# A change to a kernel

A Trainium2 kernel in raw Bass. Each change is traced through the code before it is run; then its result is given, and at the end why.

## The inputs

From the reference program:

~~~python
D_MODEL = 1024
BATCH = 1
SEQ = 512
DEPTH = 1
MIX_WIDTH = D_MODEL
POOL_WIDTH = D_MODEL // 4
POOL_WINDOWS = (2, 4, 8, 16)
POOL_GROUP = POOL_WIDTH // len(POOL_WINDOWS)
HEAD_DIM = 64
ATTN_WIDTH = MIX_WIDTH - POOL_WIDTH
N_HEADS = ATTN_WIDTH // HEAD_DIM
DILATED_CONFIGS = ((128, 1), (512, 4), (2048, 16))
BLOCK = 128
ROPE_THETA = 10000.0
IN_WIDTH = POOL_WIDTH + 3 * ATTN_WIDTH
_FF_RAW = -(-8 * D_MODEL // 3)
D_FF = ((_FF_RAW + 255) // 256) * 256
EPS = 1e-6
DEPTH_2 = 2
CHUNK = 64
N_MIXERS = 2
RET_HEADS = 4
RET_QK_DIM = 256
RET_V_DIM = 512
RET_IN = 2 * RET_HEADS * RET_QK_DIM + 2 * RET_HEADS * RET_V_DIM
SB_HEADS = 16
SB_HEAD_DIM = D_MODEL // SB_HEADS
SB_QBLOCK = 128
FFN_HIDDEN = -(-(8 * D_MODEL) // (3 * 256)) * 256
N_RET = (DEPTH_2 + 1) // 2
N_SB = DEPTH_2 // 2
_drawn_inputs = setup_inputs
def setup_inputs(seed=0):
    out = dict(first_inputs(seed))
    for name, value in second_inputs(seed + 1).items():
        if name != "x":
            out[name + "_2"] = value
    return out
def setup_inputs(seed=0):
    import zlib
    import numpy as np
    out = dict(_drawn_inputs(seed))
    spreads = {}
    factors = {'mix_norm_2': 3.348,
     'ffn_norm_2': 4.622,
     'ret_out_norm_2': 7.667,
     'sb_q_norm_2': 99.496,
     'sb_k_norm_2': 99.315}
    for name, (base, spread) in spreads.items():
        noise = np.random.default_rng([zlib.crc32(name.encode()), seed]).standard_normal(out[name].shape)
        drawn = base * np.exp(spread * noise) if base else spread * noise
        out[name] = __import__('jax').numpy.asarray(drawn.astype(out[name].dtype))
    for name, factor in factors.items():
        out[name] = (out[name] * factor).astype(out[name].dtype)
    return out
~~~

## The kernel

This version passes the check below. Parts that the changes do not touch are left out, as marked.

~~~python
from contextlib import ExitStack
import numpy as np
import concourse.bass as bass
from concourse import mybir
P = 128
T = 512
D = 1024
DC = D // P
# ... lines 9 to 18 stand in the diff
PAIRS3 = 8
TB = T // P
# ... lines 21 to 25 left out
LOG_EXP = "natural_log_exp_and_others"
U_POOL = 0
# ... lines 28 to 43 stand in the diff
G_MIX1, G_POST1, G_FFN1, G_POSTF1, G_MIX2, G_FFN2, G_MIX3, G_FFN3 = (DC * n for n in range(8))
G_POOL = 8 * DC
# ... lines 46 to 57 left out
class Unit:
    def __init__(self, first, i=0, step=0):
        assert step % 2 == 0
        self.s = first % 2
        self.m = i * (step // 2) + first // 2 if step else first // 2
        self.first = first
    def __add__(self, n):
        u = Unit(self.first + n)
        u.m = self.m + ((self.first + n) // 2 - self.first // 2)
        return u
    @property
    def index(self):
        return self.m * 2 + self.s
# ... lines 71 to 73 left out
    def at(self, index, per, but=0):
# ... lines 75 to 84 left out
def build(nc, ins, out_t):
    ctx = ExitStack()
    with ctx:
# ... lines 88 to 96 left out
        X = sb("X", [P, DC, T])
        HH = sb("HH", [P, DC, T], F32R)
        HL = sb("HL", [P, DC, T], F32R)
        RAW = [sb(f"RAW{s}", [P, HALF, P]) for s in range(2)]
        WH = [sb(f"WH{s}", [P, HALF, P], F32R) for s in range(2)]
# ... lines 102 to 120 left out
        TB22, _, SUMS7, _, _, _, TSUM = scratch([
# ... lines 122 to 157 left out
        _, QL, KL, SL, VL = scratch([
            ("UP_TO_QT2", [P, 35 * T]), ("QL", [P, RET_QT, T], F32R), ("KL", [P, RET_QT, T], F32R),
            ("SL", [P, WIDE], F32R), ("VL", [P, TB, T], F32R)])
        _, VH, _, QH, KH = scratch([
            ("HEADS_0_TO_2_H", [P, 12 * T]), ("VH", [P, TB, T], F32R), ("HEADS_0_TO_2_L", [P, 12 * T]),
            ("QH", [P, RET_QT, T], F32R), ("KH", [P, RET_QT, T], F32R)])
        SQ4, = scratch([("SQ4", [P, DC, T])])
# ... lines 165 to 175 left out
        U_LAST = U_OUT3 + 2
# ... lines 177 to 188 left out
        B = [ctx.enter_context(nc.psum_tensor(f"B{n}", [P, T], F32)) for n in range(8)]
        s_raw = [sem(f"raw_landed{s}") for s in range(2)]
        s_hi = sem("weights_hi")
        s_lo = sem("weights_lo")
# ... lines 193 to 203 left out
        s_sq_used = sem("square_added")
# ... lines 205 to 227 left out
        s_gate = sem("gate_scaled")
        s_silu = sem("silu_done")
        s_up = sem("up_scaled")
        s_hidden = sem("hidden_done")
        t_landed_1 = sem("seven_gate_blocks_landed")
        t_landed_2 = sem("seven_up_blocks_landed")
        t_b22 = sem("seven_input_block_scaled")
# ... lines 235 to 242 left out
        t_bank = sem("seven_bank_read")
        t_kept = sem("seven_partial_kept")
# ... lines 245 to 254 left out
        def gain(base, c):
            return GAINS[:, bass.ds(c + base, 1)]
        def wait_unit(eng, u):
            eng.wait_ge(s_unit, u.index + 1)
        def split_hi(act, u, chunks):
            if not chunks:
                return
            raw, wh, _ = place(u, chunks)
            act.wait_ge(s_raw[u.s], u.m * 16 + 16)
            if isinstance(u.m, int) and u.index in OWN:
                act.wait_ge(s_unit, OWN_FREE[u.index])
            elif not (isinstance(u.m, int) and u.index < 2):
                act.wait_ge(s_hi_used, u.index + 1 - back(u))
            if isinstance(u.m, int) and u.index == 4:
                act.wait_ge(s_lo, 3)
            act.copy(wh, raw).then_inc(s_hi, 1)
        def use_unit(pe, u, bank, chunks, xh, xl, k0=0, start=True, stop=True, before=None):
            if before is not None:
                start_unit(pe, u, bank, chunks, xh, xl, before, k0, start)
                finish_unit(pe, u, bank, chunks, xh, xl, before, k0, stop)
                return
            high_part(pe, u, bank, chunks, xh, xl, k0, start)
            low_part(pe, u, bank, chunks, xh, k0, stop)
# ... lines 278 to 293 left out
        def start_unit(pe, u, bank, chunks, xh, xl, before, k0=0, start=True):
# ... lines 295 to 305 left out
        def some_chunks(pe, u, bank, which, xh, xl, before, weights=None):
# ... lines 307 to 315 left out
        def finish_unit(pe, u, bank, chunks, xh, xl, before, k0=0, stop=True, weights=None):
# ... lines 317 to 322 left out
        FIRST, SECOND = slice(0, T // 2), slice(T // 2, T)
        Q1, Q2, Q7, Q6, Q5, Q3, Q4 = (slice(4 * n, 4 * n + 4) for n in range(7))
        Q12 = slice(0, 8)
        T1, T2, T3, T4 = (slice(4 * n, 4 * n + 4) for n in range(4))
# ... lines 327 to 420 left out
        def _(sp):
# ... lines 422 to 482 left out
            for c in range(DC - 1):
                sp.wait_ge(s_taken, 8 * 5 + c + 1)
                sp.dma_start(out_t[:, c, :], X[:, c, :]).then_inc(s_out, 16)
            sp.wait_ge(s_taken, 8 * 5 + DC)
            sp.dma_start(out_t[:, DC - 1, SECOND], X[:, DC - 1, SECOND]).then_inc(s_out, 16)
            sp.wait_ge(s_out, 16 * DC + 16)
        @block.gpsimd
        def _(pool):
            def split_lo(u, chunks):
# ... lines 492 to 495 left out
                pool.tensor_tensor(wl, raw, wh.bitcast(F32), ALU.subtract).then_inc(s_lo, 1)
            pool.memset(RB[:], 0.0).then_inc(s_warm, 1)
            pool.memset(UP[:], 0.0).then_inc(a_zero, 1)
# ... lines 499 to 508 stand in the diff
                    first += count
                    pool.wait_ge(s_lo, first)
# ... lines 511 to 519 left out
                if first in (U_OUT1 + 6, U_DOWN1 + 14, U_RET):
                    for n in range(count):
                        if first + n < U_RET + 4 and first == U_RET:
                            continue
                        if first + n == U_RET + 4:
                            pool.wait_ge(s_sq_used, 8 * 4 + 8)
                            pool.wait_ge(s_lo, Unit(U_RET + 4).index)
# ... lines 527 to 547 left out
        def _(pe):
# ... lines 549 to 609 left out
            def first_units_after_post(u0, which, n, mean):
# ... lines 611 to 625 left out
                for c in range(DC - 2):
                    chunk(c, SECOND if c < BY_HALVES else slice(0, T), lambda: pe.wait_ge(s_h_hi, 8 * which + c + 1),
# ... lines 628 to 635 left out
                for bank, wh, _ in units:
                    pe.matmul(bank[:], wh[:, DC - 1, :], HH[:, DC - 1, :], start=False, stop=False)
                    pe.matmul(bank[:], wh[:, DC - 1, :], HL[:, DC - 1, :], start=False, stop=False).then_inc(s_hi_used, 1)
                for bank, _, wl in units:
# ... lines 640 to 653 stand in the diff
                    use_unit(pe, Unit(u0 + 3), B[5][:], DC, HH, HL)
                    high_part(pe, Unit(u0 + 4), B[0][:], DC, HH, HL, halfway=lambda: mean_of_sum(n), at=5)
                    low_part(pe, Unit(u0 + 4), B[0][:], DC, HH)
# ... lines 657 to 670 stand in the diff
                    for c in range(4):
                        wh, wl = SH7[:, form.start + c, :], SL7[:, form.start + c, :]
# ... lines 673 to 676 left out
                        mm = pe.matmul(bank, wl, xh[:, rows.start + c, cols], start=False, stop=(c == 3),
                                       skip_group_check=True)
# ... lines 679 to 685 stand in the diff
                    pe.wait_ge(t_bank, i * 4 + (bank0 + 3))
                    product(Q1, HH, HL, upper, FIRST, a, start=True)
                    product(Q2, HH, HL, lower, FIRST, b, start=True)
# ... lines 689 to 711 stand in the diff
                    pair(i)
            def last_output(o, u0, chunks, xh, xl):
# ... lines 714 to 718 left out
                pe.wait_ge(s_lo, u.index + 1)
# ... lines 720 to 875 left out
            def first_unit(u, bank):
                for c in range(DC + 2):
                    if c in (0, 4):
                        pe.wait_ge(*((s_first_hi, 1) if c == 0 else (s_hi, u.index + 1)))
                    if c in (2, 6):
                        pe.wait_ge(*((s_first_lo, 1) if c == 2 else (s_lo, u.index + 1)))
                    if c >= 2:
                        mm = pe.matmul(bank, WL[u.s][:, c - 2, :], HH[:, c - 2, :], start=False, stop=(c == DC + 1))
                    if c < DC:
                        pe.wait_ge(s_h, c + 1)
                        pe.matmul(bank, WH[u.s][:, c, :], HH[:, c, :], start=(c == 0), stop=False)
                        hi = pe.matmul(bank, WH[u.s][:, c, :], HL[:, c, :], start=False, stop=False)
                        if c == DC - 1:
                            hi.then_inc(s_hi_used, 1)
# ... lines 890 to 898 left out
            attn_stage(None, PAIRS1 - 1)
# ... lines 900 to 906 stand in the diff
                    pe.wait_ge(r_acc, h * 3 + 3)
# ... lines 908 to 1050 left out
                    head_mean(RET_H - 1)
                pe.wait_ge(s_m, M_BASE[2] + k + 1)
# ... lines 1053 to 1059 stand in the diff
            def some_out(b, which):
                if 0 in which:
# ... lines 1062 to 1066 left out
            def third_hi(which):
                for c in which:
                    if c == 0:
                        pe.wait_ge(b_zs, 8 * PAIRS3 - 3)
                        pe.wait_ge(s_hi, U_LAST + 1)
# ... lines 1072 to 1074 left out
            def third_lo(which):
                pe.wait_ge(s_lo, U_LAST + 1)
# ... lines 1077 to 1208 left out
                stick_stage((i * 2 + 3, i + 1), 1, i * 2 + 2, 0)
            stick_stage(None, None, PAIRS3 - 1, 1)
# ... lines 1211 to 1217 stand in the diff
            EPSC = GAINS[:, G_EPS:G_EPS + 1]
            def square(n, c, b, src):
# ... lines 1220 to 1222 left out
            def input_hi(c, g):
                act.activation(HH[:, c, :], X[:, c, :], ACT.Copy, scale=gain(g, c)).then_inc(s_h_hi, 1)
# ... lines 1225 to 1227 left out
            def root(n):
                act.wait_ge(s_mean, MEANS[n])
# ... lines 1230 to 1240 stand in the diff
                    if first is not None:
                        split_hi(act, first, chunks)
                    silu(i)
                    if between is not None:
# ... lines 1245 to 1254 stand in the diff
                        act.copy(TH[:, form, :], TSUM[:, form, :]).then_inc(t_input_hi, 1)
                    for c in range(4):
                        mm = act.activation(TH[:, c, :], TSUM[:, c, :], ACT.Copy, scale=gain(g_ffn, c))
                    mm.then_inc(t_input_hi, 1)
                def load(group):
                    act.dma_start(LANDED_1, blocks[group * 2]).then_inc(t_landed_1, 16)
                    act.dma_start(R[:], blocks[group * 2 + 1]).then_inc(t_landed_2, 16)
                def weight_hi(form, src):
                    act.copy(SH7[:, form, :], src).then_inc(t_hi, 1)
                def singles_hi(i):
                    act.wait_ge(t_landed_1, i * 16 + 16 * (group0 + 1))
                    weight_hi(Q12, LANDED_1)
                def sum_7_hi(i):
                    act.wait_ge(t_sum, i * 4 + (4 * group0 + 1))
                    weight_hi(Q7, SUMS7[:, Q7, :])
                def sum_6_hi(i):
                    act.wait_ge(t_sum, i * 4 + (4 * group0 + 2))
                    weight_hi(Q6, SUMS7[:, Q6, :])
                def sum_5_hi(i):
                    act.wait_ge(t_sum, i * 4 + (4 * group0 + 4))
                    weight_hi(Q5, SUMS7[:, Q5, :])
                def sum_3_hi(i):
                    act.wait_ge(t_sum, i * 4 + (4 * group0 + 3))
                    weight_hi(Q3, S3[:])
                def single_4_hi(i):
                    act.wait_ge(t_landed_2, i * 16 + 16 * (group0 + 1))
                    weight_hi(Q4, A22)
                def products_done(i, n):
                    act.wait_ge(t_product, i * 7 + (7 * group0 + n))
                def seven(i, produce=True):
                    ahead = i + 1
                    act.wait_ge(t_lo, i * 6 + (6 * group0 + 3))
                    if produce:
                        act.dma_start(R[:], blocks[i * 2 + (2 * group0 + 3)]).then_inc(t_landed_2, 16)
                    products_done(i, 2)
                    act.copy(GS[:, FIRST], B[5][:, FIRST]).then_inc(t_second, 1)
                    if produce:
# ... lines 1292 to 1303 stand in the diff
                        sum_5_hi(ahead)
                    split_hi(act, Unit(u0 + 2 * PRO + 3, i, 2), DC)
# ... lines 1306 to 1312 stand in the diff
                        single_4_hi(ahead)
                def hidden_hi(t):
# ... lines 1315 to 1339 stand in the diff
                products_done(NS - 1, 7)
                some_hidden(range(0, 5))
                pair(NC - 2, DC, between=lambda: some_hidden(range(5, 9)))
# ... lines 1343 to 1345 left out
            def outputs(o, n, u0, per, chunks, chunks_after, gain_next=None, begun=False):
                def two(i, after, begun=False, ahead=False):
                    for b in range(2):
                        c = i * 2 + b
                        splits = range(per)
                        if begun and per == 2 and b == 0:
                            splits = (1,)
                        elif begun and per == 1:
                            splits = (1,)
                        elif ahead:
                            splits = (1,) if b == 0 else ()
# ... lines 1357 to 1518 left out
            attn_stage(None, PAIRS1 - 1)
            outputs_post(0, 1, U_OUT1, 1, DC, G_POST1, (U_FFN1, U_FFN1 + 1), (U_FFN1 + 2,))
# ... lines 1521 to 1530 stand in the diff
            act.dma_start(SN2[:], ins["sin2"]).then_inc(r_tab, 16)
            split_hi(act, Unit(U_RET + 4), DC)
            split_hi(act, Unit(U_RET + 5), DC)
            sum_hi(4)
            root(4)
            def ret_tail(h, splits, after_first=None):
# ... lines 1537 to 1541 left out
                act.activation(ACC[:], B[7][:], ACT.Ln, bias=EPSC, scale=D / (RET_VT * P)).then_inc(r_root, 1)
                act.wait_ge(r_root, h + 1)
                act.activation(ACC[:], ACC[:], ACT.Exp, scale=-0.5).then_inc(r_ro, 1)
# ... lines 1545 to 1551 left out
            def ret_head(h):
# ... lines 1553 to 1572 left out
                def silu(d):
                    act.wait_ge(r_g, h * RET_VT + d + 1)
                    act.activation(SG2[:, d, :], (TA if d % 2 == 0 else TC)[:], ACT.Silu).then_inc(r_sg, 1)
# ... lines 1576 to 1624 left out
            def stick_stage(j, jp, a, ap):
# ... lines 1626 to 1657 left out
                def weights(h):
                    hd = a * 2 + h
                    if j is None:
                        for n, (_, _, at, w) in enumerate(LATER_PIECES[h]):
                            act.wait_ge(b_arg, hd * 3 + n + 1)
                            ins_ = act.activation(LG[:, h, at:at + w], LG[:, h, at:at + w], ACT.Exp)
                        ins_.then_inc(b_w, 1)
                        return
                    act.wait_ge(b_arg, hd * 3 + 3)
                    act.activation(LG[:, h, :], LG[:, h, :], ACT.Exp).then_inc(b_w, 1)
# ... lines 1668 to 1750 left out
            act.dma_start(out_t[:, DC - 1, FIRST], X[:, DC - 1, FIRST]).then_inc(s_out, 16)
        @block.vector
        def _(dve):
# ... lines 1754 to 1762 left out
            def input_lo(which, c, g):
                dve.wait_ge(s_h_hi, c + (8 * which + 1))
                dve.scalar_tensor_tensor(out=HL[:, c, :], in0=X[:, c, :], scalar=gain(g, c),
                                         in1=HH[:, c, :].bitcast(F32), op0=ALU.mult,
                                         op1=ALU.subtract).then_inc(s_h, 1)
            def rnorm(n):
# ... lines 1769 to 1801 stand in the diff
                        dve.scalar_tensor_tensor(out=t4[:, c, :], in0=X[:, 4 + c, FIRST], scalar=gain(g_ffn, 4 + c),
                                                 in1=t2[:, c, :], op0=ALU.mult, op1=ALU.add).then_inc(t_input, 1)
                def input_sums_lo():
                    for n, form in enumerate((T3, T2, T4)):
                        dve.wait_ge(t_input_hi, 4 * f + n + 1)
                        dve.tensor_tensor(TL[:, form, :], TSUM[:, form, :], TH[:, form, :].bitcast(F32),
                                          ALU.subtract).then_inc(t_input_lo, 1)
                    dve.wait_ge(t_input_hi, 4 * f + 4)
                    for c in range(4):
                        mm = dve.scalar_tensor_tensor(out=TL[:, c, :], in0=TSUM[:, c, :],
                                                      scalar=gain(g_ffn, c), in1=TH[:, c, :].bitcast(F32),
                                                      op0=ALU.mult, op1=ALU.subtract)
                    mm.then_inc(t_input_lo, 1)
                s7, s6, s5 = (SUMS7[:, form, :] for form in (Q7, Q6, Q5))
                def sum_7(i):
                    dve.wait_ge(t_landed_1, i * 16 + 16 * (group0 + 1))
                    dve.wait_ge(t_landed_2, i * 16 + 16 * (group0 + 1))
                    dve.tensor_tensor(s7, A11, A21, ALU.add).then_inc(t_sum, 1)
                def sum_6(i):
                    dve.wait_ge(t_sum, i * 4 + (4 * group0 + 1))
                    dve.tensor_tensor(s6, s7, A22, ALU.add).then_inc(t_sum, 1)
                def sum_3(i):
                    dve.wait_ge(t_sum, i * 4 + (4 * group0 + 2))
                    dve.tensor_tensor(S3[:], s6, A12, ALU.add).then_inc(t_sum, 1)
                def minus_sum_5():
                    dve.scalar_tensor_tensor(out=s5, in0=A21, scalar=-1.0, in1=A22, op0=ALU.mult,
                                             op1=ALU.subtract).then_inc(t_sum, 1)
                def lo(i, n, form, x):
                    dve.wait_ge(t_hi, i * 6 + (6 * group0 + n))
                    dve.tensor_tensor(SL7[:, form, :], x, SH7[:, form, :].bitcast(F32),
                                      ALU.subtract).then_inc(t_lo, 1)
                def low_singles(i):
                    dve.wait_ge(t_sum, i * 4 + (4 * group0 + 3))
                    lo(i, 1, Q12, LANDED_1)
                def products_done(i, n):
                    dve.wait_ge(t_product, i * 7 + (7 * group0 + n))
                a, c_ = B[4][:, FIRST], B[6][:, FIRST]
                def weights(u):
                    dve.wait_ge(s_hi, u.index + 1)
                    dve.wait_ge(s_unit, u.index - 1)
                    raw, wh, wl = place(u)
                    dve.tensor_tensor(wl, raw, wh.bitcast(F32), ALU.subtract).then_inc(s_lo, 1)
                def seven(i, produce=True):
                    ahead = i + 1
                    lo(i, 6, Q4, A22)
                    lo(i, 5, Q3, S3[:])
                    up_and_hidden(i + (PRO - 1), B[1][:])
                    dve.wait_ge(t_second, i + (group0 + 1))
# ... lines 1850 to 1856 stand in the diff
                    if produce:
                        products_done(i, 3)
                        dve.wait_ge(t_lo, i * 6 + 6 * (group0 + 1))
# ... lines 1860 to 1867 left out
                    dve.wait_ge(t_seventh, i + (group0 + 1))
                    dve.tensor_tensor(US[:, SECOND], US[:, SECOND], a, ALU.subtract).then_inc(t_bank, 1)
                    if produce:
                        minus_sum_5()
                        lo(ahead, 2, Q7, s7)
                    products_done(i, 6)
# ... lines 1874 to 1880 stand in the diff
                    dve.tensor_tensor(HD[:, i, :], GS[:], US[:], ALU.mult).then_inc(t_hidden, 1)
                    dve.wait_ge(t_hidden, i + (group0 + 1))
# ... lines 1883 to 1890 left out
                def opening_gate(n):
# ... lines 1892 to 1918 stand in the diff
                end = u0 + 2 * (NC - 2)
                weights(Unit(end))
                up_and_hidden(NC - 3, B[1][:])
# ... lines 1922 to 1933 left out
            def outputs(o, n, u0, per, post, which=None, g=None, by_halves=False, third=None, last=False):
                def two(i, banks=(0, 1)):
                    for b in range(2):
                        c = i * 2 + b
                        if not post:
                            wait_unit(dve, Unit(u0 + (2 + b if by_halves else per * b + per - 1), i, 2 * per))
                            dve.tensor_tensor(X[:, c, :], X[:, c, :], B[banks[b]][:], ALU.add).then_inc(s_taken, 1)
# ... lines 1941 to 1991 left out
            def after_post(t, base, which, g, n, root, lows={}):
                def scale(c, half, done):
# ... lines 1994 to 1996 left out
                def lo(c, half, done):
                    dve.scalar_tensor_tensor(out=HL[:, c, half], in0=X[:, c, half], scalar=gain(g, c),
                                             in1=HH[:, c, half].bitcast(F32), op0=ALU.mult,
                                             op1=ALU.subtract).then_inc(done, 1)
# ... lines 2001 to 2198 left out
            for j in range(1, PAIRS1):
                attn_stage(j, j - 1)
# ... lines 2201 to 2208 stand in the diff
            after_post(1, DC, 2, G_MIX2, 4, 3, lows={4: U_RET + 2, 7: U_RET + 3})
            rnorm(4)
            dve.wait_ge(r_tab, 32)
            dve.tensor_tensor(CS2[:], CS2[:], RB[:], ALU.mult).then_inc(r_cs, 1)
            dve.tensor_tensor(SN2[:], SN2[:], RB[:], ALU.mult).then_inc(r_cs, 1)
            dve.wait_ge(r_cs, 2)
            RET_STEPS = 2 * 3 + RET_VT
            def ret_tail(h):
# ... lines 2217 to 2220 left out
                for d in range(RET_VT):
# ... lines 2222 to 2227 left out
                    dve.tensor_tensor(O2[:, d, :], O2[:, d, :], SG2[:, d, :], ALU.mult).then_inc(r_p, 1)
# ... lines 2229 to 2231 left out
            def ret_head(h):
# ... lines 2233 to 2250 left out
                def qk_lo(n):
                    lo_, x, hi = ((QL, QT2, QH), (KL, KT2, KH))[n]
# ... lines 2253 to 2264 left out
                def scale(n, bank, dst, done):
# ... lines 2266 to 2299 left out
            def lo(h, d):
                t = h * RET_VT + d
                dve.wait_ge(s_m_hi, t + (M_BASE[2] + 1))
                dve.wait_ge(r_p, t + 1)
                dve.tensor_tensor(M2L[:, t, :], O2[:, d, :], M2H[:, t, :].bitcast(F32), ALU.subtract).then_inc(s_m, 1)
# ... lines 2305 to 2481 left out
def unit_tiles(w):
    k, n = w.shape
    return w.reshape(k // P, P, n // P, P).transpose(2, 1, 0, 3)
def halves(tiles):
    n, _, k, _ = tiles.shape
    return tiles.reshape(n, P, 2, k // 2, P).transpose(0, 2, 1, 3, 4).reshape(2 * n, P, k // 2, P)
def interleaved(*parts):
    return np.stack(parts, axis=1).reshape(-1, *parts[0].shape[1:])
def layout(i):
# ... lines 2491 to 2499 left out
            ret_parts.append(ret[base + per * h:base + per * (h + 1)])
    sb = unit_tiles(i["sb_w_in_2"][0])
# ... lines 2502 to 2515 stand in the diff
        cols += [i["mix_norm_2"][n].reshape(DC, P).T, i["ffn_norm_2"][n].reshape(DC, P).T]
    cols.append(i["pool_scale"][0].reshape(POOL_TILES, P).T)
    cols.append(i["ret_out_norm_2"][0].reshape(RET_H * RET_VT, P).T)
# ... lines 2519 to 2546 left out
~~~

## The check

Each version is built for the chip and then run in the instruction-level simulator with its race detector on. The run must end, and the outputs must be finite and agree with the reference within bounds. A version can fail by a data race, a semaphore race, a deadlock, NaN or inf, wrong values, a read of memory that it has not written, or a refusal by the build. The simulator fills memory that was never written with NaN and refuses most reads of bytes that still belong to an earlier tile.

## Change 1, to the kernel above

~~~diff
--- before.py
+++ after.py
@@ -9,10 +9,12 @@
 FF = 2816
 FC = FF // P
 HALF = FC // 2
-NS = 8
-NC = FC - NS
-PRO = 4
-EARLY = NS + NC - 2
+SEVEN = (7, 8, 8)
+OPENING = (6, 4, 4)
+CLASSIC = tuple(FC - n for n in SEVEN)
+SEVEN_BASE = tuple(sum(SEVEN[:f]) for f in range(3))
+CLASSIC_BASE = tuple(sum(CLASSIC[:f + 1]) - CLASSIC[f] for f in range(3))
+BANK_BASE = tuple(4 * (SEVEN_BASE[f] + f) for f in range(3))
 POOL_TILES = 2
 PAIRS1 = 6
 RET_H, RET_QT, RET_VT = 4, 2, 4
@@ -28,16 +30,16 @@
 U_ATTN = U_POOL + POOL_TILES
 U_OUT1 = U_ATTN + 3 * PAIRS1
 U_FFN1 = U_OUT1 + DC
-U_DOWN1 = U_FFN1 + 2 * NC
+U_DOWN1 = U_FFN1 + 2 * CLASSIC[0]
 U_RET = U_DOWN1 + 2 * DC
 RET_UNITS = 2 * RET_QT + 2 * RET_VT
 U_RETO = U_RET + RET_H * RET_UNITS
 U_FFN2 = U_RETO + 2 * DC
-U_DOWN2 = U_FFN2 + 2 * NC
+U_DOWN2 = U_FFN2 + 2 * CLASSIC[1]
 U_SB = U_DOWN2 + 2 * DC
 U_OUT3 = U_SB + 3 * PAIRS3
 U_FFN3 = U_OUT3 + DC
-U_DOWN3 = U_FFN3 + 2 * NC
+U_DOWN3 = U_FFN3 + 2 * CLASSIC[2]
 U_END = U_DOWN3 + 2 * DC
 STRETCHES = [(U_DOWN1, DC, False), (2 * DC, HALF, True), (U_DOWN2 - U_RET, DC, False), (2 * DC, HALF, True),
              (U_DOWN3 - U_SB, DC, False), (2 * DC, HALF, True)]
@@ -499,10 +501,10 @@
             pool.memset(WA[:], 0.0).then_inc(a_zero, 1)
             pool.memset(WB[:], 0.0).then_inc(a_zero, 1)
             first = 0
-            by_vector = 2 * NC - 4
-            cuts = [(U_OUT1 + 6, DC), (U_FFN1 + 4 - U_OUT1 - 6, DC), (by_vector, 0), (14, HALF), (2, HALF), (6, DC)]
-            stretches = cuts + [(U_FFN2 + 4 - U_RET - 6, DC), (by_vector, 0), (U_SB - U_DOWN2, HALF), (2, DC),
-                                (U_LAST - U_SB - 2, DC), (U_FFN3 + 4 - U_LAST, DC), (by_vector, 0),
+            by_vector = [2 * n - 4 for n in CLASSIC]
+            cuts = [(U_OUT1 + 6, DC), (U_FFN1 + 4 - U_OUT1 - 6, DC), (by_vector[0], 0), (14, HALF), (2, HALF), (6, DC)]
+            stretches = cuts + [(U_FFN2 + 4 - U_RET - 6, DC), (by_vector[1], 0), (U_SB - U_DOWN2, HALF), (2, DC),
+                                (U_LAST - U_SB - 2, DC), (U_FFN3 + 4 - U_LAST, DC), (by_vector[2], 0),
                                 (U_END - U_DOWN3, HALF)]
             for count, chunks in stretches:
                 if not chunks:
@@ -640,14 +642,15 @@
                     pe.matmul(bank[:], wl[:, DC - 2, :], HH[:, DC - 2, :], start=False, stop=False)
                     pe.matmul(bank[:], wl[:, DC - 1, :], HH[:, DC - 1, :], start=False, stop=True).then_inc(s_unit, 1)
             def ffn(f, u0, before, n=None):
+                PRO, NS, NC, c0, g0 = OPENING[f], SEVEN[f], CLASSIC[f], CLASSIC_BASE[f], SEVEN_BASE[f]
                 def pair(i, before=None):
                     if before is None:
-                        pe.wait_ge(s_gate, i + NC * f)
+                        pe.wait_ge(s_gate, i + c0)
                     use_unit(pe, Unit(u0, i, 2), B[0][:], DC, HH, HL, before=before)
                     if before is not None and n is not None:
                         mean_of_sum(n)
                     if before is None:
-                        pe.wait_ge(s_up, i + NC * f)
+                        pe.wait_ge(s_up, i + c0)
                     use_unit(pe, Unit(u0 + 1, i, 2), B[1][:], DC, HH, HL)
                 if before is None:
                     pe.wait_ge(s_taken, 8)
@@ -657,14 +660,21 @@
                     use_unit(pe, Unit(u0 + 5), B[1][:], DC, HH, HL)
                     pe.wait_ge(s_gate, 1)
                     use_unit(pe, Unit(u0 + 6), B[2][:], DC, HH, HL)
-                    pe.wait_ge(s_up, PRO - 1)
+                    pe.wait_ge(s_up, 3)
                     use_unit(pe, Unit(u0 + 7), B[1][:], DC, HH, HL)
+                    pe.wait_ge(s_gate, 3)
+                    use_unit(pe, Unit(u0 + 8), B[0][:], DC, HH, HL)
+                    use_unit(pe, Unit(u0 + 9), B[3][:], DC, HH, HL)
+                    pe.wait_ge(s_gate, 4)
+                    use_unit(pe, Unit(u0 + 10), B[2][:], DC, HH, HL)
+                    pe.wait_ge(s_up, 4)
+                    use_unit(pe, Unit(u0 + 11), B[1][:], DC, HH, HL)
                 else:
                     pair(0, before)
-                    pe.wait_ge(s_gate, NC * f + 1)
+                    pe.wait_ge(s_gate, c0 + 1)
                     for n, bank in ((1, 2), (2, 4), (3, 0)):
                         if n == 3:
-                            pe.wait_ge(s_up, NC * f + 1)
+                            pe.wait_ge(s_up, c0 + 1)
                         use_unit(pe, Unit(u0 + 2 * n), B[bank][:], DC, HH, HL)
                         use_unit(pe, Unit(u0 + 2 * n + 1), B[bank + 1][:], DC, HH, HL)
                 def product(form, xh, xl, rows, cols, bank, start=False):
@@ -679,7 +689,7 @@
                     mm.then_inc(t_product, 1)
                 a, b, c_ = B[4][:, FIRST], B[5][:, FIRST], B[6][:, FIRST]
                 upper, lower, every = slice(0, 4), slice(4, 8), slice(0, T // 2)
-                lo0, bank0 = 6 * NS * f, (4 * NS + 4) * f
+                lo0, bank0 = 6 * g0, BANK_BASE[f]
                 def seven(i):
                     gate, up = Unit(u0 + 2 * PRO, i, 2), Unit(u0 + 2 * PRO + 1, i, 2)
                     pe.wait_ge(t_lo, i * 6 + (lo0 + 1))
@@ -689,23 +699,23 @@
                     pe.wait_ge(t_lo, i * 6 + (lo0 + 2))
                     pe.wait_ge(t_bank, i * 4 + (bank0 + 4))
                     product(Q7, TH, TL, T3, every, c_, start=True)
-                    pe.wait_ge(s_gate, i + (NC * f + PRO))
+                    pe.wait_ge(s_gate, i + (c0 + PRO))
                     high_part(pe, gate, B[0][:], DC, HH, HL)
                     pe.wait_ge(t_lo, i * 6 + (lo0 + 5))
                     pe.wait_ge(t_bank, i * 4 + (bank0 + 5))
                     product(Q6, TH, TL, T2, every, a)
                     low_part(pe, gate, B[0][:], DC, HH)
                     pe.wait_ge(t_lo, i * 6 + (lo0 + 6))
-                    pe.wait_ge(t_kept, i + (NS * f + 1))
+                    pe.wait_ge(t_kept, i + (g0 + 1))
                     product(Q5, TH, TL, T1, every, a)
-                    pe.wait_ge(s_up, i + (NC * f + PRO))
+                    pe.wait_ge(s_up, i + (c0 + PRO))
                     high_part(pe, up, B[1][:], DC, HH, HL)
                     pe.wait_ge(t_bank, i * 4 + (bank0 + 6))
                     product(Q3, HH, HL, lower, SECOND, a)
                     product(Q4, TH, TL, T4, every, c_)
                     low_part(pe, up, B[1][:], DC, HH)
                 pe.wait_ge(t_input_lo, 4 * (f + 1))
-                pe.wait_ge(s_up, NC * f + PRO - 1)
+                pe.wait_ge(s_up, c0 + PRO - 1)
                 with pe.Fori(0, NS) as i:
                     seven(i)
                 with pe.Fori(PRO + NS, NC) as i:
@@ -900,7 +910,7 @@
             outputs(0, U_OUT1, 1, DC, M1H, M1L, ready_m1, started=2, halves=((1, 6), (7, 5)))
             first_units_after_post(U_FFN1, 1, 1, 5)
             ffn(0, U_FFN1, None, n=2)
-            pe.wait_ge(s_gate, NC)
+            pe.wait_ge(s_gate, CLASSIC[0])
             outputs(1, U_DOWN1, 2, HALF, MH, ML, lambda k: pe.wait_ge(s_m, M_BASE[1] + k + 1), halves=((6, 5), (7, 4)))
             def head_mean(h):
                 if isinstance(h, int):
@@ -1053,7 +1063,7 @@
             outputs_by_halves(2, U_RETO, DC, M2H, M2L, ready_m2)
             pe.wait_ge(s_taken, 8 * 3 - 1)
             ffn(1, U_FFN2, ready_h(3), n=5)
-            pe.wait_ge(s_gate, 2 * NC)
+            pe.wait_ge(s_gate, CLASSIC_BASE[2])
             outputs(3, U_DOWN2, 2, HALF, MH, ML, lambda k: pe.wait_ge(s_m, M_BASE[3] + k + 1))
             def ready_m3(k):
                 pe.wait_ge(s_m, M_BASE[4] + k + 1)
@@ -1211,7 +1221,7 @@
             outputs(4, U_OUT3, 1, DC, M3H, M3L, ready_m3, started=3)
             pe.wait_ge(s_taken, 8 * 5 - 1)
             ffn(2, U_FFN3, ready_h(5), n=7)
-            pe.wait_ge(s_gate, 3 * NC)
+            pe.wait_ge(s_gate, CLASSIC_BASE[2] + CLASSIC[2])
             outputs(5, U_DOWN3, 2, HALF, MH, ML, lambda k: pe.wait_ge(s_m, M_BASE[5] + k + 1), last=True)
         @block.scalar
         def _(act):
@@ -1230,11 +1240,16 @@
                 act.activation(ACC[:], B[7][:], ACT.Ln, bias=EPSC).then_inc(s_root, 1)
                 act.wait_ge(s_root, n + 1)
                 act.activation(RB[:], ACC[:], ACT.Exp, scale=-0.5).then_inc(s_rb, 1)
-            def ffn(f, u0, chunks_after, ahead=()):
+            def input_block(f):
                 g_ffn = (G_FFN1, G_FFN2, G_FFN3)[f]
-                group0 = NS * f
+                for c in range(4):
+                    act.activation(TB22[:, c, :], X[:, 4 + c, SECOND], ACT.Copy,
+                                   scale=gain(g_ffn, 4 + c)).then_inc(t_b22, 1)
+            def ffn(f, u0, chunks_after):
+                g_ffn = (G_FFN1, G_FFN2, G_FFN3)[f]
+                PRO, NS, NC, c0, group0 = OPENING[f], SEVEN[f], CLASSIC[f], CLASSIC_BASE[f], SEVEN_BASE[f]
                 def silu(i):
-                    act.wait_ge(s_gate, i + (NC * f + 1))
+                    act.wait_ge(s_gate, i + (c0 + 1))
                     act.activation(SG[:], G1[:], ACT.Silu).then_inc(s_silu, 1)
                 def pair(i, chunks, splits=None, between=None):
                     first, second = (Unit(u0 + 2, i, 2), Unit(u0 + 3, i, 2)) if splits is None else splits
@@ -1245,10 +1260,6 @@
                         between()
                     if second is not None:
                         split_hi(act, second, chunks)
-                def input_block():
-                    for c in range(4):
-                        act.activation(TB22[:, c, :], X[:, 4 + c, SECOND], ACT.Copy,
-                                       scale=gain(g_ffn, 4 + c)).then_inc(t_b22, 1)
                 def input_sums_hi():
                     for n, form in enumerate((T3, T2, T4)):
                         act.wait_ge(t_input, 12 * f + 4 * n + 4)
@@ -1292,12 +1303,12 @@
                         act.dma_start(LANDED_1, blocks[i * 2 + (2 * group0 + 2)]).then_inc(t_landed_1, 16)
                     products_done(i, 3)
                     act.copy(US[:, SECOND], B[6][:, FIRST]).then_inc(t_seventh, 1)
-                    split_hi(act, Unit(u0 + 2 * PRO + 2, i, 2), DC)
                     products_done(i, 4)
                     act.copy(CW, B[4][:, FIRST]).then_inc(t_kept, 1)
                     if produce:
                         singles_hi(ahead)
                         sum_7_hi(ahead)
+                    split_hi(act, Unit(u0 + 2 * PRO + 2, i, 2), DC)
                     silu(i + PRO)
                     if produce:
                         sum_6_hi(ahead)
@@ -1306,7 +1317,7 @@
                     if produce:
                         products_done(i, 6)
                         sum_3_hi(ahead)
-                    act.wait_ge(t_bank, i * 4 + ((4 * NS + 4) * f + 7))
+                    act.wait_ge(t_bank, i * 4 + (BANK_BASE[f] + 7))
                     act.activation(GS[:], GS[:], ACT.Silu).then_inc(t_silu, 1)
                     if produce:
                         products_done(i, 7)
@@ -1315,25 +1326,40 @@
                     if t < NS:
                         act.wait_ge(t_hidden, group0 + t + 1)
                     else:
-                        act.wait_ge(s_hidden, NC * f + t - NS + 1)
+                        act.wait_ge(s_hidden, c0 + t - NS + 1)
                     act.copy(MH[:, t, :], HD[:, t, :]).then_inc(s_m_hi, 1)
                 def some_hidden(tiles):
                     for t in tiles:
                         hidden_hi(t)
                 act.preload_act_table(ACT.Silu)
-                splits = list(ahead) + [None] * (PRO - len(ahead))
-                pair(0, DC, splits[0])
-                input_block()
-                load(group0)
-                pair(1, DC, splits[1])
-                input_sums_hi()
-                pair(2, DC, splits[2])
-                singles_hi(0)
-                split_hi(act, Unit(u0 + 2, 3, 2), DC)
-                for hi in (sum_7_hi, sum_6_hi, sum_5_hi, sum_3_hi, single_4_hi):
-                    hi(0)
-                silu(3)
-                split_hi(act, Unit(u0 + 3, 3, 2), DC)
+                def first_weights():
+                    for hi in (sum_7_hi, sum_6_hi, sum_5_hi, sum_3_hi, single_4_hi):
+                        hi(0)
+                if f == 0:
+                    pair(0, DC, (None, None))
+                    pair(1, DC, (Unit(u0 + 6), None))
+                    load(group0)
+                    pair(2, DC, (Unit(u0 + 7), None))
+                    input_sums_hi()
+                    pair(3, DC)
+                    singles_hi(0)
+                    split_hi(act, Unit(u0 + 10), DC)
+                    first_weights()
+                    silu(4)
+                    split_hi(act, Unit(u0 + 11), DC)
+                    pair(5, DC)
+                else:
+                    pair(0, DC)
+                    input_block(f)
+                    load(group0)
+                    pair(1, DC)
+                    input_sums_hi()
+                    pair(2, DC)
+                    singles_hi(0)
+                    split_hi(act, Unit(u0 + 8), DC)
+                    first_weights()
+                    silu(3)
+                    split_hi(act, Unit(u0 + 9), DC)
                 with act.Fori(0, NS - 1) as i:
                     seven(i)
                 seven(NS - 1, produce=False)
@@ -1521,10 +1547,11 @@
             after_post(0, 1, U_OUT1 + 7, 0, (1, 6), (7, 5), G_POST1, G_FFN1)
             split_hi(act, Unit(U_FFN1 + 3), DC)
             split_hi(act, Unit(U_FFN1 + 4), DC)
+            input_block(0)
             sum_hi(2)
             split_hi(act, Unit(U_FFN1 + 5), DC)
             root(2)
-            ffn(0, U_FFN1, HALF, ahead=((None, None), (None, Unit(U_FFN1 + 6)), (None, Unit(U_FFN1 + 7))))
+            ffn(0, U_FFN1, HALF)
             outputs_post(1, 3, U_DOWN1, 2, HALF, G_POSTF1, (U_DOWN1 + 14, U_DOWN1 + 15), (U_RET, U_RET + 1))
             after_post(1, 3, U_DOWN1 + 15, DC, (6, 5), (7, 4), G_POSTF1, G_MIX2, Unit(U_RET + 2))
             act.dma_start(CS2[:], ins["cos2"]).then_inc(r_tab, 16)
@@ -1769,33 +1796,34 @@
                 dve.wait_ge(s_rb, n + 1)
             def ffn(f, u0, banks=()):
                 g_ffn = (G_FFN1, G_FFN2, G_FFN3)[f]
-                group0 = NS * f
+                PRO, NS, NC, c0, group0 = OPENING[f], SEVEN[f], CLASSIC[f], CLASSIC_BASE[f], SEVEN_BASE[f]
                 def gate_scaled(i, gate):
                     wait_unit(dve, Unit(u0, i, 2))
                     dve.tensor_tensor(G1[:], gate, RB[:], ALU.mult).then_inc(s_gate, 1)
                 def up_and_hidden(i, up):
                     wait_unit(dve, Unit(u0 + 1, i, 2))
                     dve.tensor_tensor(U1[:], up, RB[:], ALU.mult).then_inc(s_up, 1)
-                    dve.wait_ge(s_silu, i + (NC * f + 1))
-                    dve.wait_ge(s_up, i + (NC * f + 1))
+                    dve.wait_ge(s_silu, i + (c0 + 1))
+                    dve.wait_ge(s_up, i + (c0 + 1))
                     dve.tensor_tensor(HD[:, i + NS, :], SG[:], U1[:], ALU.mult).then_inc(s_hidden, 1)
-                    dve.wait_ge(s_hidden, i + (NC * f + 1))
+                    dve.wait_ge(s_hidden, i + (c0 + 1))
                 def pair(i, gate, up):
                     gate_scaled(i, gate)
                     up_and_hidden(i, up)
-                def input_sums():
-                    d1, t2, t3, t4 = (TSUM[:, form, :] for form in (T1, T2, T3, T4))
-                    b22 = TB22
+                d1, t2, t3, t4 = (TSUM[:, form, :] for form in (T1, T2, T3, T4))
+                def difference():
                     dve.tensor_tensor(d1, X[:, 0:4, SECOND], X[:, 0:4, FIRST], ALU.subtract).then_inc(t_difference, 1)
+                def input_sum_3():
                     for c in range(4):
                         dve.wait_ge(t_b22, 4 * f + c + 1)
                         dve.scalar_tensor_tensor(out=t3[:, c, :], in0=X[:, c, SECOND], scalar=gain(g_ffn, c),
-                                                 in1=b22[:, c, :], op0=ALU.mult,
+                                                 in1=TB22[:, c, :], op0=ALU.mult,
                                                  op1=ALU.subtract).then_inc(t_input, 1)
+                def input_sums_2_4():
                     dve.wait_ge(t_difference, f + 1)
                     for c in range(4):
                         dve.scalar_tensor_tensor(out=t2[:, c, :], in0=d1[:, c, :], scalar=gain(g_ffn, c),
-                                                 in1=b22[:, c, :], op0=ALU.mult,
+                                                 in1=TB22[:, c, :], op0=ALU.mult,
                                                  op1=ALU.subtract).then_inc(t_input, 1)
                     for c in range(4):
                         dve.wait_ge(t_input, 12 * f + 4 + c + 1)
@@ -1850,7 +1878,7 @@
                     dve.tensor_tensor(GS[:, FIRST], GS[:, FIRST], a, ALU.add).then_inc(t_bank, 1)
                     lo(i, 3, Q6, s6)
                     weights(Unit(u0 + 2 * PRO, i, 2))
-                    dve.wait_ge(t_bank, i * 4 + ((4 * NS + 4) * f + 5))
+                    dve.wait_ge(t_bank, i * 4 + (BANK_BASE[f] + 5))
                     dve.tensor_tensor(GS[:, FIRST], GS[:, FIRST], RB[:, FIRST], ALU.mult).then_inc(t_first_half, 1)
                     lo(i, 4, Q5, s5)
                     weights(Unit(u0 + 2 * PRO + 1, i, 2))
@@ -1874,7 +1902,7 @@
                     dve.tensor_tensor(GS[:, SECOND], a, RB[:, SECOND], ALU.mult).then_inc(t_bank, 1)
                     products_done(i, 7)
                     dve.tensor_tensor(US[:, FIRST], c_, CW, ALU.subtract).then_inc(t_bank, 1)
-                    dve.wait_ge(t_bank, i * 4 + ((4 * NS + 4) * f + 8))
+                    dve.wait_ge(t_bank, i * 4 + (BANK_BASE[f] + 8))
                     dve.tensor_tensor(US[:], US[:], RB[:], ALU.mult).then_inc(t_up_scaled, 1)
                     dve.wait_ge(t_silu, i + (group0 + 1))
                     dve.wait_ge(t_up_scaled, i + (group0 + 1))
@@ -1892,27 +1920,62 @@
                     gate_scaled(n, B[banks[n][0]][:])
                 def opening_up(n):
                     up_and_hidden(n, B[banks[n][1]][:])
-                opening_gate(0)
-                opening_up(0)
-                input_sums()
-                opening_gate(1)
-                dve.wait_ge(s_lo, u0 + 4)
-                weights(Unit(u0 + 4))
-                opening_up(1)
-                weights(Unit(u0 + 5))
-                input_sums_lo()
-                opening_gate(2)
-                weights(Unit(u0 + 6))
-                opening_up(2)
-                dve.sem_inc(t_bank, 4)
-                sum_7(0)
-                sum_6(0)
-                sum_3(0)
-                minus_sum_5()
-                weights(Unit(u0 + 7))
-                low_singles(0)
-                lo(0, 2, Q7, s7)
-                opening_gate(3)
+                def first_sums():
+                    sum_7(0)
+                    sum_6(0)
+                    sum_3(0)
+                    minus_sum_5()
+                if f == 0:
+                    dve.wait_ge(s_lo, u0 + 4)
+                    weights(Unit(u0 + 4))
+                    weights(Unit(u0 + 5))
+                    difference()
+                    input_sum_3()
+                    rnorm(2)
+                    opening_gate(0)
+                    opening_up(0)
+                    weights(Unit(u0 + 6))
+                    opening_gate(1)
+                    opening_up(1)
+                    opening_gate(2)
+                    weights(Unit(u0 + 7))
+                    input_sums_2_4()
+                    opening_up(2)
+                    dve.sem_inc(t_bank, 4)
+                    weights(Unit(u0 + 8))
+                    input_sums_lo()
+                    opening_gate(3)
+                    opening_up(3)
+                    weights(Unit(u0 + 9))
+                    weights(Unit(u0 + 10))
+                    first_sums()
+                    opening_gate(4)
+                    low_singles(0)
+                    opening_up(4)
+                    weights(Unit(u0 + 11))
+                    lo(0, 2, Q7, s7)
+                    opening_gate(5)
+                else:
+                    opening_gate(0)
+                    opening_up(0)
+                    difference()
+                    input_sum_3()
+                    input_sums_2_4()
+                    opening_gate(1)
+                    dve.wait_ge(s_lo, u0 + 4)
+                    weights(Unit(u0 + 4))
+                    opening_up(1)
+                    weights(Unit(u0 + 5))
+                    input_sums_lo()
+                    opening_gate(2)
+                    weights(Unit(u0 + 6))
+                    opening_up(2)
+                    dve.sem_inc(t_bank, 4)
+                    first_sums()
+                    weights(Unit(u0 + 7))
+                    low_singles(0)
+                    lo(0, 2, Q7, s7)
+                    opening_gate(3)
                 with dve.Fori(0, NS - 1) as i:
                     seven(i)
                 seven(NS - 1, produce=False)
@@ -2201,8 +2264,7 @@
             attn_stage(None, PAIRS1 - 1)
             outputs(0, 1, U_OUT1, 1, True)
             after_post(0, 0, 1, G_FFN1, 2, 1)
-            rnorm(2)
-            ffn(0, U_FFN1, ((2, 3), (4, 5), (0, 1), (2, 1)))
+            ffn(0, U_FFN1, ((2, 3), (4, 5), (0, 1), (2, 1), (0, 3), (2, 1)))
             outputs(1, 3, U_DOWN1, 2, True)
             weights_lo(Unit(U_RET))
             weights_lo(Unit(U_RET + 1))
@@ -2502,14 +2564,14 @@
     ffn = [unit_tiles(i["ffn_w_in_2"][n]) for n in range(2)]
     small = [
         w_in[:POOL_TILES], interleaved(q, k, v), unit_tiles(i["w_out"][0]),
-        interleaved(unit_tiles(i["w_gate"][0])[NS:], unit_tiles(i["w_up"][0])[NS:]),
+        interleaved(unit_tiles(i["w_gate"][0])[SEVEN[0]:], unit_tiles(i["w_up"][0])[SEVEN[0]:]),
         *ret_parts,
-        halves(unit_tiles(i["ret_w_o_2"][0])).reshape(DC // 2, 2, 2, P, DC, P).swapaxes(1, 2).reshape(2 * DC, P, DC, P), interleaved(ffn[0][NS:FC], ffn[0][FC + NS:]),
+        halves(unit_tiles(i["ret_w_o_2"][0])).reshape(DC // 2, 2, 2, P, DC, P).swapaxes(1, 2).reshape(2 * DC, P, DC, P), interleaved(ffn[0][SEVEN[1]:FC], ffn[0][FC + SEVEN[1]:]),
         interleaved(*(sb[PAIRS3 * n:PAIRS3 * (n + 1)] for n in range(3))), unit_tiles(i["sb_w_o_2"][0]),
-        interleaved(ffn[1][NS:FC], ffn[1][FC + NS:]),
+        interleaved(ffn[1][SEVEN[2]:FC], ffn[1][FC + SEVEN[2]:]),
     ]
-    seven = [interleaved(unit_tiles(i["w_gate"][0])[:NS], unit_tiles(i["w_up"][0])[:NS]),
-             interleaved(ffn[0][:NS], ffn[0][FC:FC + NS]), interleaved(ffn[1][:NS], ffn[1][FC:FC + NS])]
+    seven = [interleaved(unit_tiles(i["w_gate"][0])[:SEVEN[0]], unit_tiles(i["w_up"][0])[:SEVEN[0]])]
+    seven += [interleaved(ffn[n][:SEVEN[n + 1]], ffn[n][FC:FC + SEVEN[n + 1]]) for n in range(2)]
     large = [halves(unit_tiles(w)) for w in (i["w_down"][0], i["ffn_w_out_2"][0], i["ffn_w_out_2"][1])]
     cols = [i[n].reshape(DC, P).T for n in ("ln_pre_mix", "ln_post_mix", "ln_pre_ffn", "ln_post_ffn")]
     for n in range(2):
~~~

### Trace

1. Inventory, in diff order.
 - Constants: `NS`, `NC`, `PRO`, `EARLY` become per-layer tuples and bases.
 - Unit bases use `CLASSIC[f]`. Pool stretches use `by_vector[f]`.
 - PE: waits use `c0`, `g0`, `BANK_BASE`. Layer 0 opens with units u0+8 to u0+11 in B0, B3, B2, B1.
 - ACT: `input_block` becomes a separate function, called before `sum_hi(2)` in layer 0. The opening is rewritten. In `seven` one `split_hi` moves after `sum_7_hi(ahead)`.
 - DVE: input sums are split in three, `rnorm(2)` moves inside `ffn`, and the layer-0 opening has six pairs.
 - Host layout slices by `SEVEN[f]`.

2. Constants. CLASSIC=(15,14,14), SEVEN_BASE=(0,7,15), CLASSIC_BASE=(0,15,29), BANK_BASE=4*(0,8,17)=(0,32,68). Units: U_FFN1=28, U_DOWN1=58, U_RET=74, U_RETO=122, U_FFN2=138, U_DOWN2=166, U_SB=182, U_OUT3=206, U_FFN3=214, U_DOWN3=242, U_END=258. Every base stays even, so slot parity holds. `OWN`, `back`, `place` and any use of `EARLY` lie in left-out lines.

3. Does `s_lo` still count units? Pool's first stretch counts 26 units, then 6 (up to 32), then it skips 26 and waits for 58=U_DOWN1. DVE must supply 32 to 57. Its opening does u0+4 to u0+11. `seven(i)` does u0+12+2i and +13+2i for i=0..6, up to u0+25. `end`=u0+26 starts the tail, as u0+24 did for 14 pairs. For layer 1: 14, 2, 6, then 62 units reach 142, and 24 more reach 166. The counts close.

4. Do the ACT splits cover each unit once? Before `ffn(0)`: u0+3, +4, +5. Then `pair(1)` does +6, `pair(2)` +7, `pair(3)` +8 and +9, then +10, +11, and `pair(5)` +12, +13. `seven(0)` takes +14 and +15; `seven(6)` reaches +27. `pair(NC - 2)`=pair(13) takes +28 and +29. For layers 1 and 2, `Unit(u0 + 8)` has the same index as `Unit(u0 + 2, 3, 2)`. No unit is missed or doubled.

5. Banks on PE in layer 0. DVE banks are (2,3),(4,5),(0,1),(2,1),(0,3),(2,1).
 - Unit 8 is gate 4 in B0; gate 2 was read by `s_gate` 3, which is waited.
 - Unit 9 in B3 needs up 0 read; `s_up` 3 was waited already.
 - Unit 10 in B2 needs gate 3: `s_gate` 4.
 - Unit 11 in B1 needs up 3: `s_up` 4.
 - Before the loop PE waits `s_up` 5, so B3 (up 4) and B5 (up 1) are drained. Unit 12 in B0 waits `s_gate` 6; unit 13 in B1 waits `s_up` 6, and DVE's `up_and_hidden(i + (PRO - 1), B[1][:])` reads up 5 from B1.
 Each reuse has its wait on the semaphore carried by the reading instruction.

6. Can the longer opening deadlock? DVE is followed, in numbers relative to u0.
 - W4 needs hi 4 and units up to 2: PE's post stretch gives them. W5 needs hi 5, whose split needs the high part of 3, and unit 3 done. Neither needs RB.
 - `input_sum_3` needs `t_b22`, issued on ACT before split 5. `rnorm(2)`, whose body is `dve.wait_ge(s_rb, n + 1)`, needs the mean placed halfway in unit 4's high part, then `root(2)`.
 - gate 0, silu 0, up 0. W6 needs split 6 (high part of 4) and unit 4 done, with W4 already issued.
 - gate 1, up 1, gate 2. W7 needs split 7, the first act of `pair(2)`, and unit 5 done through W5.
 - `input_sums_2_4`, then up 2 with silu 2. W8 needs split 8, after `input_sums_hi`, whose `t_input` 4, 8, 12 are already supplied; unit 6 needs `s_gate` 1.
 - gate 3 needs unit 6; up 3 needs unit 7, allowed by `s_up` 3. W9 needs split 9 after silu 3. W10 needs split 10 after `singles_hi(0)`, and unit 8, allowed by `s_gate` 3.
 - First sums give `t_sum` 1 to 4. gate 4 lets silu 4 run after the five high weights. W11 needs split 11 and unit 9; gate 5 needs unit 10, allowed by `s_gate` 4.
 - ACT's `pair(5)` needs high parts 10 and 11 and gate 5. All exist. The chain has no cycle.

7. G1, SG, U1 reuse: gate i+1 follows up i, which waits for silu i; silu i+1 waits for gate i+1, issued after the `s_hidden` wait. WAR and RAW are both semaphore-covered.

8. Removing the early RB wait: does `difference()` read X too soon on the same engine? The Trainium skill's VectorE page says a same-engine read after write needs a semaphore. W5's `wait_ge(s_unit, u.index - 1)` requires unit 3 finished, and that unit uses every HH and HL chunk, made from the final X. The later t2 read of d1 keeps `wait_ge(t_difference, f + 1)`. On ACT, X chunks 4..7 were already read there to form HH in `after_post`, whose body is left out.

9. Scratch lifetimes. TB22 and TSUM are written earlier in layer 0, and S3 now lives across `opening_up(3..4)` partly: `sum_3(0)` precedes up 4, and `lo(0, 5, Q3, S3[:])` follows it. Would S3 overlap U1? The allocation is left out, and nothing printed ties them, so no fault can be rested on it. The same holds for TB22 against the squares.

10. `seven` with the moved split. Split of 2PRO+2+2i now waits for `t_product` 4 and `t_sum` of the next group. DVE in trip i consumes only units 2PRO+2i and +1, split in the previous trip or the opening (12, 13). So `sum_7(ahead)` does not depend on the moved split, and PE's Q6 does not either. First trip, middle trip and trip NS-1 (which skips the produce parts) run.

11. Cross-layer counters: `t_bank` after layer 0 is 4+28=32, after layer 1 it is 68. `t_lo` is 42, then 90, equal to 6*g0. `s_gate` totals 15, 29, 43, matching the waits before the outputs. PE's `Fori(PRO + NS, NC)` is 13..14, then 12..13.

12. Values: HD tiles 0..6 come from seven and 7..21 from `HD[:, i + NS, :]`. `hidden_hi` splits at NS the same way, and the host slices gate and up at 7, 8, 8. Down-projection order is untouched. `blocks` index 2*group0 starts layer 1 at 14, as laid out.

13. Forecast: the riskiest new access is the early write of TB22 and TSUM with reads of X. The X side closes through W5's `s_unit` wait for DVE's reads, and through the earlier reads of X in `after_post` for ACT's; the overlays rest on left-out allocations. Banks, counts and the wait graph all close, so a pass is expected.

Verdict before the run: it passes the check (chance of passing: 80 in 100).

### Result

The version failed with a data race.

~~~text
RaceCondition: Single-core race (core 0)
WRITE(TB22) without proper synchronization with prior op READ(SQ4) which is DVE instruction #320, but this WRITE is only synchronized with DVE instructions through #319.
Prior Instruction I-9836 : DVE TensorTensor out=[dt.float32@ACC_set:[[512, 128], [1, 512]]] in=[dt.float32@SQ4_set:[[4096, 128], [1, 512]], dt.float32@SQ4_set+512:[[4096, 128], [1, 512]]] op=AluOpType.add  update:S[square_added]+=2
Current Instruction I-7285 : ACT Activation out=[dt.float32@TB22_set:[[1024, 128], [1, 256]]] in=[dt.float32@X_set+2304:[[4096, 128], [1, 256]], 0, dt.float32@GAINS_set+20:[[85, 128], [1, 1]], 0] func=ActivationFunctionType.Copy  update:S[seven_input_block_scaled]++1
~~~

## Trying a fix

The message says that ACT's first write of `TB22` is not ordered after DVE instruction #320, which adds the first two chunks of `SQ4` into `ACC` and raises `square_added` by 2. ACT is ordered only after DVE #319. `TB22` and `SQ4` are both scratch tensors and share bytes. The change calls `input_block(0)` before `sum_hi(2)`; the old call came after `pair(0)`, whose `silu` waits for a gate scaled by `RB`, made from those squares. The new call lacks that order. A repair must put the completed square sum before all four `TB22` writes. `sum_hi(2)` reads that sum, so its left-out body likely waits for the last add. Placing `input_block(0)` directly after it needs no new count and keeps the block ahead of `root(2)`. Layers 1 and 2 still call it after `pair(0)`.

~~~diff
--- before.py
+++ after.py
@@ -1548,6 +1548,6 @@
             split_hi(act, Unit(U_FFN1 + 3), DC)
             split_hi(act, Unit(U_FFN1 + 4), DC)
+            sum_hi(2)
             input_block(0)
-            sum_hi(2)
             split_hi(act, Unit(U_FFN1 + 5), DC)
             root(2)
~~~

Every add continues the sum in ACC, so the wait inside `sum_hi(2)` should order ACT after all reads of `SQ4`. DVE issues these adds before its ffn opening, so `input_sum_3` waiting for `t_b22` closes no cycle, and no count moves. The remaining risk is a second overlay fault in the long opening, such as `TSUM`, `S3` or landed blocks over bytes still in use, since their placement is left out. Chance of passing: 70 in 100.

The patched version passed the check.

The run confirms that the order after `sum_hi(2)` is enough for the race detector and that the run still ends; the patched version was not run on a chip. The patch cures the fault: `TB22` is now written after the sum. It gives up only the chance to start the block before `sum_hi(2)`, and keeps it ahead of split 5 and `root(2)`. What `sum_hi` waits for remains a guess at a left-out body, as the try says. The try's "must put the completed square sum before all four `TB22` writes" asks for more than the rule does: only readers and writers of the shared bytes count. The message shows `TB22` as 1024 elements per partition, so if it starts where `SQ4` starts, it covers chunks 0 and 1 alone, and a wait that covers DVE #320 would do.

## Why change 1 failed

The deciding rule is that a write needs a semaphore path from an earlier reader of the same bytes on another engine, whatever name the reader used; the message applies it, and the Trainium skill's architecture page calls unsynchronised access to the same memory a real hazard. Before the change, the call came after `root(2)` and `silu(0)`, which both wait for results made from the sum, and after `sum_hi(2)`. On a chip, an ACT write that came first would spoil the sum of squares and so `RB`. Whether the timing lets it happen was not run.

The trace in hindsight. Step 9 raised the right question and dropped it: "The same holds for TB22 against the squares", set aside because "The allocation is left out". The printed lines point to an overlap: `TB22, _, SUMS7` and `SQ4, = scratch([("SQ4", [P, DC, T])])` both start their lists, and the fillers `"UP_TO_QT2"` and `"HEADS_0_TO_2_H"` suggest that the lists share a base.

With that overlap in view, the question was which wait on ACT covers the last read of the squares. The moved call had neither `sum_hi(2)` nor `root(2)` before it.

Step 8 tested the move only against reads of X, and step 13 repeated that the "X side closes" while leaving the write's destination open, yet forecast a pass. Step 6 used the position of `input_block` only to show progress; absence of a cycle says nothing about the overwritten bytes.

To carry over. When a write into overlaid scratch moves earlier on its engine, list the last readers and writers of every other name on those bytes, and find the wait at or before the new place that covers each of them, directly or through other waits.
